# A change to a kernel

A Trainium2 kernel in raw Bass. Each change is traced through the code before it is run; then its result is given, and at the end why.

## The inputs

From the reference program:

~~~python
D_MODEL = 1024
BATCH = 1
SEQ = 512
DEPTH = 2
DEC_BATCH = 8
DEC_SEQ = 16
PAST_LEN = 256
CHUNK = 64
N_EVEN = (DEPTH + 1) // 2
N_ODD = DEPTH // 2
RMS_EPS = 1e-6
LN_EPS = 1e-5
CONF_DIM = 512
CONF_WIDTH = 31
SSD_HEADS = 8
SSD_HEAD_DIM = 64
SSD_DIM = SSD_HEADS * SSD_HEAD_DIM
SSD_STATE = 128
SSD_GROUPS = 2
SSD_CONV = 4
SSD_XBC = SSD_DIM + 2 * SSD_GROUPS * SSD_STATE
SSD_CHUNK = CHUNK
EV_PROJ = 2 * CONF_DIM + SSD_DIM + SSD_XBC + SSD_HEADS
EV_MIX = CONF_DIM + SSD_DIM
SC_DIM = 512
SC_WIDTH = 3
FOX_HEADS = 8
FOX_HEAD_DIM = 64
FOX_DIM = FOX_HEADS * FOX_HEAD_DIM
Q_BLOCK = 128
OD_PROJ = 3 * SC_DIM + 3 * FOX_DIM + FOX_HEADS
OD_MIX = SC_DIM + FOX_DIM
MEM_TOKENS = 256
MEM_HEADS = 4
MEM_HEAD_DIM = 128
MEM_DIM = MEM_HEADS * MEM_HEAD_DIM
FFN_DIM = -(-8 * D_MODEL // (3 * 256)) * 256
kernel_name = 'hybrid_stream_encoder_step'
~~~

The reference program's inputs, by name, type and shape:

~~~text
x_prompt: float32 [1, 512, 1024]
x_sample: float32 [8, 16, 1024]
state_conf_conv: float32 [1, 8, 30, 512]
state_ssd_conv: float32 [1, 8, 3, 1024]
state_ssd: float32 [1, 8, 8, 64, 128]
state_sconv: float32 [1, 8, 2, 512]
cache_fox_k: float32 [1, 8, 256, 8, 64]
cache_fox_v: float32 [1, 8, 256, 8, 64]
cache_fox_logf: float32 [1, 8, 256, 8]
cache_mem_k: float32 [2, 8, 256, 4, 128]
cache_mem_v: float32 [2, 8, 256, 4, 128]
mem_prompt: float32 [1, 256, 1024]
norm_mix_g: float32 [2, 1024]
norm_cross_g: float32 [2, 1024]
norm_mem_g: float32 [2, 1024]
norm_ffn_g: float32 [2, 1024]
ev_w_in: float32 [1, 1024, 2568]
ev_w_out: float32 [1, 1024, 1024]
conf_dw_w: float32 [1, 31, 512]
conf_dw_b: float32 [1, 512]
conf_ln_g: float32 [1, 512]
conf_ln_b: float32 [1, 512]
ssd_conv_w: float32 [1, 4, 1024]
ssd_conv_b: float32 [1, 1024]
ssd_dt_bias: float32 [1, 8]
ssd_a_log: float32 [1, 8]
ssd_d: float32 [1, 8]
ssd_norm_g: float32 [1, 512]
od_w_in: float32 [1, 1024, 3080]
od_w_out: float32 [1, 1024, 1024]
sconv_w: float32 [1, 3, 512]
fox_q_norm_g: float32 [1, 64]
fox_k_norm_g: float32 [1, 64]
fox_f_bias: float32 [1, 8]
xa_wq: float32 [2, 1024, 512]
xa_wk: float32 [2, 1024, 512]
xa_wv: float32 [2, 1024, 512]
xa_wo: float32 [2, 512, 1024]
xa_q_norm_g: float32 [2, 128]
xa_k_norm_g: float32 [2, 128]
ffn_w1: float32 [2, 1024, 2816]
ffn_w3: float32 [2, 1024, 2816]
ffn_w2: float32 [2, 2816, 1024]
~~~

## The kernel

This version passes the check below. Parts that the changes do not touch are left out, as marked.

~~~python
from contextlib import ExitStack
import numpy as np
import concourse.bass as bass
from concourse import mybir
F32 = mybir.dt.float32
F32R = mybir.dt.float32r
BF16 = mybir.dt.bfloat16
ALU = mybir.AluOpType
ACT = mybir.ActivationFunctionType
AX_X = mybir.AxisListType.X
P = 128
D = 1024
KD = D // P
# ... lines 14 to 27 left out
MH, MT = 4, 256
# ... lines 29 to 39 left out
WCH = 2048
LAYERS = 2
# ... lines 42 to 45 left out
for _n, _w in (("ident", P), ("ones", P), ("half", P), ("identb", P // 2), ("cmaskb", P // 2), ("lmaskb", P // 2),
               ("smaskb", P // 2), ("selb", 2 * P), ("hotb", NH), ("d8", NH), ("nd16", P), ("odd", 2),
               ("r16", P), ("m16", STEP)):
    _place(CONST, _n, _w)
EARLY = 2 * P
PAR = {}
for _n, _w in (("wdt", KD * NH), ("wf", KD * NH), ("mix0", KD), ("mix1", KD), ("cross0", KD), ("cross1", KD), ("mem0", KD), ("mem1", KD),
               ("ffn0", KD), ("ffn1", KD), ("cw", 4 * CW), ("cb", 4), ("lng", 4), ("lnb", 4),
               ("xw", KD * XW), ("xb", KD), ("gn", 4), ("sw", 4 * SW), ("fq", 1), ("fk", 1),
               ("xq0", 1), ("xq1", 1), ("xk0", 1), ("xk1", 1), ("dskip", 4),
# ... lines 56 to 62 stand in the diff
               ("odout", 8),
               ("q1", 4), ("xo1", 10), ("xt1", 2), ("wo1", 8)):
# ... lines 65 to 71 stand in the diff
               + [(f"q1.{j}", 1) for j in range(4)] + [("ffn1", 8)]):
    _keys = _n.startswith("mk")
    _a, _m = _a + _c, _m + _keys
    APPLIED[_n] = _a
    if not _n.startswith("cross"):
        NORM.append((_keys, _m if _keys else _a))
# ... lines 78 to 84 stand in the diff
        if _n == "var":
            USED.append(("conv", 3 + max(1, _k)))
        elif _n not in ADDS:
            USED.append(("summed", _s + _k + 1))
        elif _k > ADDS[_n]:
            USED.append(("summed", _s + 2))
        else:
            USED.append(("added", ADDED0[_n] + max(1, _k)))
    _s += {"mean": 1, "var": 1, "gn": 2, "evout": 0, "odout": 0, "wo0": 1, "wo1": 1, "down0": 1}.get(_n, 2 if _n in ADDS else _c)
CHUNKS, CHUNK, PIECE0 = [], {}, {"_": 0}
def _chunks(name, count, width, ends):
    CHUNK[name] = len(CHUNKS)
    CHUNKS.extend(("w_" + name, i, width, ends(i)) for i in range(count))
def _pairs(tile):
    return lambda i: ("tile", TILE0[tile] + 2 * i + 2)
# ... lines 100 to 110 left out
for _p, _n in enumerate(PASSES):
    USES += [("up", PASS0[_p] + _f, _s) for _f in range(_n) for _s in range(2)] + [("down", _p, _j) for _j in range(KD)]
# ... lines 113 to 115 left out
def _cross_ffn(l):
    PIECE0["q" + l] = PIECE0["_"]
    PIECE0["_"] += 4
    _chunks("q" + l, 2, WCH, _pieces("q" + l))
    _chunks("wo" + l, 4, 4 * 256, _pairs("wo" + l))
    for p, n in enumerate(PASSES):
        for f in range(PASS0[p], PASS0[p] + n):
            CHUNK["up" + l, f] = len(CHUNKS)
            CHUNKS.append(("w_up" + l, f, WCH, ("op_low", OPERANDS * int(l) + OPERAND0[f + 1])))
        down = f"down{l}{p}"
# ... lines 126 to 137 stand in the diff
_cross_ffn("0")
for _n, _c in (("cgu", 4), ("gb", 2), ("fqk", 4)):
    if _n == "gb":
        _chunks("fv", 2, WCH, lambda i: ("tile", TILE0["fvb"] + 1))
    PIECE0[_n] = PIECE0["_"]
    PIECE0["_"] += 2 * _c
    _chunks(_n, _c, WCH, _pieces(_n))
_chunks("odout", 4, WCH, _pairs("odout"))
_cross_ffn("1")
def xbc_tile(j):
    return TILE0["xbc"] + j
# ... lines 149 to 169 left out
def build(nc, dram):
    ctx = ExitStack()
    with ctx:
# ... lines 173 to 189 left out
        with nc.sbuf_tensor("ring_split", [P, RING, WCH], F32R) as ring_r:
            pass
        ring = sb("ring", [P, RING, WCH])
# ... lines 193 to 196 left out
        rstd = sb("rstd", [P, 2, T])
        tmp = work[:, 2:4, :]
        mkT = sb("mkT", [P, LAYERS, MH, MT])
# ... lines 200 to 273 left out
        memx = arena[:, scan_room:scan_room + KD * MT].rearrange("p (k m) -> p k m", k=KD)
# ... lines 275 to 277 left out
        memh = arena[:, xbcc_at:xbcc_at + LAYERS * KD * MT].rearrange("p (l k m) -> p l k m", l=LAYERS, k=KD)
# ... lines 279 to 281 left out
        dtb = dt_rows[0:NH]
        mem_eps = r(MT)
# ... lines 284 to 313 left out
        eps_row = mkT[:, 0].rearrange("p a b -> p (a b)")[:, 0:T]
# ... lines 315 to 325 left out
        def caches(pair_at):
            return [(Region(at)(2, MH, MT), Region(at2)(2, 2, 512)) for at, at2 in pair_at]
        CACHE = 2 * MH * MT
# ... lines 329 to 365 left out
            return TILE0["glu"] + n if n < 8 else xbc_tile(n - 8) if n < 16 else z_tile(n - 16)
# ... lines 367 to 400 left out
        wsum = [a.rearrange("p a b -> p (a b)")[:, 512 * i:512 * i + 512].rearrange("p (k n) -> p k n", k=4)
                for a in (mkT[:, 0], mv[:, 0]) for i in range(2)]
        G = [ctx.enter_context(nc.psum_tensor(f"G{i}", [P, 1024], F32)) for i in range(2)]
# ... lines 404 to 453 left out
        stat_read, rstd_ready = sem("stat_read"), sem("rstd_ready")
        applied = sem("applied")
        mk_applied, pool_self = sem("mk_applied"), sem("pool_self")
# ... lines 457 to 459 left out
        dt_abs, dt_log, cs_ready, de_ready = map(sem, ("dt_abs", "dt_log", "cs_ready", "de_ready"))
# ... lines 461 to 487 left out
        def read_wait(eng, n):
            eng.wait_ge(read[n % 2], n // 2 + 1)
# ... lines 490 to 566 left out
        def _(sp):
            sp.dma_start(memx, dram["mem"]).then_inc(mem_in, 16)
            sp.dma_start(const[:, 0:EARLY], dram["const"][:, 0:EARLY]).then_inc(ones_in, 16)
            sp.dma_start(par[:, :], dram["par"]).then_inc(par_in, 16)
            def load(c, idx, free):
                array, _, width, _ = CHUNKS[c]
# ... lines 573 to 575 left out
                sp.dma_start(ring[:, c % RING, 0:width], dram[array][idx].rearrange("a p n -> (a p) n"))\
# ... lines 577 to 587 left out
            def short_conv_states():
                sp.wait_ge(sc_in, 16 * 4)
                for j in range(4):
                    read_wait(sp, TILE0["cgu"] + 2 * j + 1)
# ... lines 592 to 594 left out
            for c in range(2, len(CHUNKS)):
                if c == CHUNK["fqk"]:
                    short_conv_states()
                if c == CHUNK["q0"]:
# ... lines 599 to 612 left out
        def _(pool):
# ... lines 614 to 621 left out
                pool.dma_start(aglu[:, j, CPROMPT:].rearrange("p (r t) -> p r t", r=REQ)[:, :, 0:CW - 1],
                               dram["conf_state"][:, j]).then_inc(pads_in, 16)
            for j in range(KD):
# ... lines 625 to 634 stand in the diff
            def front_low(n):
                pool.wait_ge(front_high, n)
                src, lo = front_piece(n)
                for half, hi in enumerate(front_hi(n)):
# ... lines 639 to 645 stand in the diff
            for j in range(4):
                if j in (1, 2):
                    front_low(2 * j + 2)
                if j < 3:
                    front_low(2 * j + 3)
                read_wait(pool, TILE0["glu"] + 2 * j + 1)
                store(dram["o_conf_p"][:, j], aglu[:, j, SEQ:SEQ + CW - 1], early=True)
# ... lines 653 to 660 stand in the diff
                    pool.wait_ge(early_outs, 16 * EARLY_OUTS)
                    pool.wait_ge(conv, 8 * CW)
                    pool.wait_ge(xbc_done, 1)
                    pool.dma_start(h0T, dram["ssd_state"]).then_inc(state_in, 16)
                read_wait(pool, xbc_tile(j))
# ... lines 666 to 668 left out
            for n in range(18, 20):
                front_low(n)
            stores_landed()
            pool.wait_ge(mk_applied, LAYERS * MH)
            store(dram["o_mk"], mkT[:, :, :, :])
            read_wait(pool, TILE0["mv1"])
            read_wait(pool, TILE0["mv1"] + 1)
# ... lines 676 to 720 left out
            cross_weights(0, TILE0["evout"], TILE0["evout"] + 7)
# ... lines 722 to 733 left out
            for q in range(2, len(PIECES1)):
                if q == 10:
                    read_wait(pool, TILE0["cgu"] + 7)
                    nc.gpsimd.memset(flog[0:FLOG_ROWS], 0.0).then_inc(pool_self, 1)
                    pool.wait_ge(pool_self, LAYERS * MH + 1)
# ... lines 739 to 761 left out
            for c in range(NCH):
                read_wait(pool, fv_tile(c))
# ... lines 764 to 784 left out
        def _(pe):
# ... lines 786 to 795 left out
            def project(n, wslot, col, KT, rhs, cols=256, width=T, normed=None, halfway=None, scaled=None):
                out = begin(n)
                wide = min(512, width)
                for k in range(KT):
# ... lines 800 to 806 left out
                    if width > 512:
                        m = mm(out[:, 512:width], w, rhs(k)[:, 512:width], first, last)
# ... lines 809 to 829 left out
            def stat(k, tiles, ones, width=T, src=None):
# ... lines 831 to 839 left out
                wide = min(512, width)
                m = mm(QF[:, 0:wide], ones, src[:, 0:wide], k == 0, k == tiles - 1)
                if width > 512:
                    m = mm(QF[:, 512:width], ones, src[:, 512:width], k == 0, k == tiles - 1)
# ... lines 844 to 860 left out
            def residual_stat(name, width=T):
                pe.wait_ge(added, ADDED0[name] + KD - 2)
                nready[0] += KD - 1
                stat(0, 2, ones, width, src=rstd[:, nstat[0] % 2, :])
                stat(1, 2, ones, width)
# ... lines 866 to 876 left out
            def narrow_sum(n, n_parts, parts):
                out = begin(n)
                read_wait(pe, n_parts)
# ... lines 880 to 882 left out
            def frame_major(n, lhs, sa, sc, beside):
                out = begin(n)
                for k in range(KD):
                    if k in beside:
                        beside[k]()
# ... lines 888 to 892 left out
            def key_stat(l, j):
                if l == 0:
                    pe.wait_ge(mem_key_eps, j + 1)
                stat(0, 1, ones, MT)
            def memory_keys(l):
                for n in range(4):
                    if n % 2 == 0:
# ... lines 900 to 906 stand in the diff
                        nready[0] += KD - 1
                        stat(0, 2, ones, MT, src=total)
                        pe.wait_ge(sq_ready, KD)
                        for m2 in range(2):
                            fr = slice(m2 * P, (m2 + 1) * P)
                            mm(Q[:, 1, 256 + m2:257 + m2], total[:, fr], ones[:, 0:1], True, False,
                               skip_group_check=True)
                            m = mm(Q[:, 1, 256 + m2:257 + m2], last[:, fr], ones[:, 0:1], False, True,
# ... lines 915 to 928 stand in the diff
                pe.wait_ge(conv_added, adds)
                stat(0, 1, ones, src=rstd[:, nstat[0] % 2, :])
            def front_plain():
                begin(TILE0["glu"])
                out, s = GF[TILE0["glu"] % 2], chunk(CHUNK["glu"])
                for k in range(KD):
                    pe.wait_ge(applied, APPLIED["mix0"] - KD + 1 + k)
# ... lines 936 to 939 left out
            def front_project(n, halfway=None):
# ... lines 941 to 944 left out
                for k in range(KD):
# ... lines 946 to 951 left out
                            m = mm(out[:, fr], w, xs[:, k, fr], k + part == 0, k == KD - 1 and part == 2)
                    if halfway is not None and k == KD // 2 - 1:
# ... lines 954 to 970 stand in the diff
            n = TILE0["tok"]
            out = begin(n)
            pe.wait_ge(const_in, 16)
            pe.wait_ge(de_ready, 1)
            for v in range(2):
                for c in range(NCH):
                    at = (v * NCH + c) * NH
                    nc.tensor.transpose(out[:, at:at + NH], dtb[:, 1 + v, c * P:(c + 1) * P], ident[0:NH, 0:NH])
# ... lines 979 to 1070 left out
            read_wait(pe, z_tile(2))
            read_wait(pe, z_tile(3))
# ... lines 1073 to 1083 left out
            n, s = TILE0["evout"], chunk(CHUNK["evout"])
# ... lines 1085 to 1123 left out
            def cross_and_ffn(l):
# ... lines 1125 to 1134 left out
                def scores(it):
# ... lines 1136 to 1141 left out
                    for sl in range(2):
                        o = S[:, b, sl * MT:(sl + 1) * MT]
                        if it < 8:
                            qt, hh = cross_item(it)
                            hh += sl
                            m = mm(o, xq[l][:, hh, qt * P:(qt + 1) * P], mkT[:, l, hh, :], True, True)
# ... lines 1148 to 1167 left out
                def values(it):
# ... lines 1169 to 1171 left out
                    for sl in range(2):
# ... lines 1173 to 1179 left out
                        for kh in range(2):
                            for e, hp in QUARTERS:
                                at = 64 * e + 32 * hp
                                m = mm(out[at:at + 32, sl * MT:(sl + 1) * MT], xPT[:, b, 2 * sl + kh, at:at + 32],
                                       xcache[l][pair][1][:, e, kh, hp * MT:(hp + 1) * MT], kh == 0, kh == 1,
                                       tile_position=(0, at))
                    m.then_inc(tile_done, 1)
                def run_turns(it):
                    out = begin(TILE0[f"xt{l}"] + it - 8)[:, 512:1024]
                    read_wait(pe, TILE0[f"xo{l}"] + it)
# ... lines 1190 to 1217 left out
                read_wait(pe, TILE0[f"xt{l}"])
                read_wait(pe, TILE0[f"xt{l}"] + 1)
# ... lines 1220 to 1224 left out
                def tile_free(n):
# ... lines 1226 to 1228 left out
                    elif n < 3:
                        read_wait(pe, TILE0[f"wo{l}"] + 6 + n // 2)
# ... lines 1231 to 1481 left out
            read_wait(pe, TILE0["fqk"] + 6)
            read_wait(pe, TILE0["fqk"] + 7)
# ... lines 1484 to 1510 left out
        def _(act):
            nsq, nsum, nstat, nself = [0], [0], [0], [0]
            def A(*a, **k):
                return nc.scalar.activation(*a, **k)
# ... lines 1515 to 1518 left out
            def square(src, width=T):
                if nsq[0] >= 2:
                    how, count = USED[nsq[0] - 2]
                    act.wait_ge({"summed": sq_used, "added": added, "conv": conv_added}[how], count)
                A(sq[:, nsq[0] % 2, 0:width], src, ACT.Square).then_inc(sq_ready, 1)
                nsq[0] += 1
            def sums(tiles):
# ... lines 1526 to 1532 left out
                return rstd[:, m % 2, :]
            def inv_std(tiles, scale, eps=0, width=T):
                r = sums(tiles)[:, 0:width]
                A(r, QF[:, 0:width], ACT.Ln, scale=scale, bias=small[:, eps:eps + 1]).then_inc(stat_read, 1)
                act.wait_ge(stat_read, nstat[0])
                A(r, r, ACT.Exp, scale=-0.5).then_inc(rstd_ready, 1)
            def log_exp_table():
                nc.scalar.preload_act_table_set("natural_log_exp_and_others")
            def residual_inv_std(tiles):
                inv_std(tiles, 1.0 / D)
            def evacuate(dst, n, func=ACT.Copy, width=T, out=G):
                tile_wait(act, n)
                A(dst, out[n % 2][:, 0:width], func).then_inc(read[n % 2], 1)
            def head_norms(dst, n0, tiles, scale, width=T, out=G, after=None, first=None, eps=0, last=None, ahead=None):
                for j in range(tiles):
                    if ahead:
                        ahead(j)
                    evacuate(dst(j), n0 + j, width=width, out=out)
                    if after:
                        after(j)
                    read_wait(act, n0 + j)
                    square(dst(j), width)
                    if first and j == 0:
                        first()
                    if j:
                        inv_std(1, scale, eps, width)
                if last:
                    last()
                inv_std(1, scale, eps, width)
            def high_row(out, j, gain):
                A(out[0][j] if isinstance(out, list) else out[:, 0, j, :], x[:, j, :], ACT.Copy, scale=pr(gain, j)).then_inc(h_hi, 1)
# ... lines 1564 to 1570 left out
            def residual_squares(name, each=None):
                for j in range(KD):
                    read_wait(act, TILE0[name] + j)
                    if each:
                        each(j)
                    square(x[:, j, :])
# ... lines 1577 to 1590 left out
            log_exp_table()
            act.wait_ge(small_ready, 1)
            act.wait_ge(mem_in, 16)
            for k in range(KD):
                square(memx[:, k, :], MT)
            def memory_scales():
                r = sums(2)[:, 0:MT]
                act.wait_ge(mem_tok, 1)
                own(A(mem_rtok[:, :], Q[:, 1, 256:258], ACT.Ln, scale=1.0 / D, bias=small[:, 0:1]))
                A(mem_rtok[:, :], mem_rtok[:, :], ACT.Exp, scale=-0.5)
                A(r, QF[:, 0:MT], ACT.Ln, scale=1.0 / D, bias=small[:, 0:1]).then_inc(stat_read, 1)
                act.wait_ge(stat_read, nstat[0])
                own(A(mem_eps, r, ACT.Exp))
                A(r, r, ACT.Exp, scale=-0.5).then_inc(rstd_ready, 1)
            def memory_values(l, m2):
                if l:
                    evacuate(mv[:, l, m2, :], TILE0[f"mv{l}"] + m2, width=512)
                    return
# ... lines 1609 to 1628 stand in the diff
                if n >= 3:
                    tile_wait(act, front_tile(n - 2))
# ... lines 1631 to 1641 stand in the diff
            front_high_part(2)
            t0 = TILE0["glu"]
            for j in range(4):
                if j >= 2:
                    read_wait(act, t0 + 2 * (j - 2) + 1)
                evacuate(tmp[:, j % 2, :], t0 + 2 * j, ACT.Sigmoid, out=GF)
                if j in (1, 2):
                    front_high_part(2 * j + 2)
                if j < 3:
                    front_high_part(2 * j + 3)
            act.wait_ge(par_in, 16)
            evacuate(dt_parts, TILE0["dtp"])
# ... lines 1654 to 1661 stand in the diff
                tile_wait(act, n)
                a, b = padded(xbcp, j, XW - 1, XPROMPT, XREQ, XW - 1)
                A(a, GF[n % 2][:, 0:SEQ], ACT.Copy)
                A(b, runs(GF[n % 2][:, SEQ:T]), ACT.Copy).then_inc(read[n % 2], 1)
            def xbc_first(j):
                act.wait_ge(conv, 8 * CW)
                if j >= 2:
                    act.wait_ge(xbc_done, j - 1)
                read_wait(act, xbc_tile(j))
                a, b = padded(xbcp, j, 0, XPROMPT, XREQ, 0)
                for out, src in ((S[:, j % 2, :], a), (runs(tmp[:, j % 2, SEQ:T]), b)):
                    ins = A(out, src, ACT.Identity, scale=pr("xw", j * XW), bias=pr("xb", j))
                ins.then_inc(xfirst, 1)
            def xbc_silu(j):
                act.wait_ge(xconv, 2 * (XW - 1) * (j + 1))
                A(xbcc[:, j, 0:SEQ], S[:, j % 2, :], ACT.Silu)
                A(xbcc[:, j, SEQ:T], tmp[:, j % 2, SEQ:T], ACT.Silu).then_inc(xbc_done, 1)
                if j + 2 < KD:
                    xbc_first(j + 2)
            def z_gate(j):
                evacuate(zs[:, j, :], z_tile(j), ACT.Silu, out=GF)
            act.wait_ge(dt_abs, 1)
            own(A(dtb[:, 2, :], dtb[:, 2, :], ACT.Exp, scale=-1.0))
            A(small[0:NH, 3:4], pr("alog", 0, NH), ACT.Exp)
            A(dtb[:, 2, :], dtb[:, 2, :], ACT.Ln, bias=small[0:NH, 2:3]).then_inc(dt_log, 1)
            def conv_mean():
                r = sums(1)
                A(r, QF[:, 0:T], ACT.Copy).then_inc(stat_read, 1)
                act.wait_ge(stat_read, nstat[0])
                A(r, r, ACT.Copy, scale=1.0 / CONF).then_inc(rstd_ready, 1)
            xbc_rows(0)
            front_high_part(10)
            xbc_rows(1)
            front_high_part(11)
            xbc_rows(2)
# ... lines 1697 to 1730 stand in the diff
            tile_wait(act, n)
# ... lines 1732 to 1745 stand in the diff
            RUN = NCH - 1
            def chunk_squares(c):
                fr = slice(c * P, (c + 1) * P)
                act.wait_ge(gated, c + 1)
                A(work[:, :, fr], h[:, 4:8, fr], ACT.Square).then_inc(gn_squared, 1)
            for c in range(NCH):
                act.wait_ge(pm_ready, c)
                for gr in range(2):
                    act.wait_ge(scan_l, 2 * c + gr + 1)
                    A(Lm[:, 4 * gr:4 * gr + 4, :].rearrange("p a b -> p (a b)"), S[:, gr, :], ACT.Exp)\
                        .then_inc(lm_ready, 1)
                if c:
# ... lines 1758 to 1760 left out
                    A(Ee[c % 2].rearrange("p a b -> p (a b)"), scan_E, ACT.Exp).then_inc(ee_ready, 1)
# ... lines 1762 to 1766 left out
                else:
                    for i in range(2):
                        m = A(brun[:, i, :], scan_B, ACT.Copy, scale=cst("odd")[:, i:i + 1])
# ... lines 1770 to 1781 left out
            def evout_high(i):
                c = CHUNK["evout"] + i // 2
                if i >= 4:
                    tile_wait(act, TILE0["evout"] + i - 2)
# ... lines 1786 to 1789 left out
            for gr in range(2):
                inv_std(1, 1.0 / 256)
# ... lines 1792 to 1795 left out
            def cross_and_ffn(l):
                act.wait_ge(outs, 16 * (ODD_OUTS if l else SCAN_OUTS))
                first = NX * l
                def exps(it):
# ... lines 1800 to 1803 left out
                    for sl in range(2):
                        m = A(xP[:, it % 3, sl, :], S[:, b, sl * MT:(sl + 1) * MT], ACT.Exp, scale=SCALE_X,
# ... lines 1806 to 1842 left out
                inv_std(1, 1.0 / D)
# ... lines 1844 to 1913 left out
                for p, n in enumerate(PASSES):
# ... lines 1915 to 1920 left out
                    if last and l == 0:
                        log_exp_table()
                    for j in range(KD):
# ... lines 1924 to 1932 left out
                        if last and l == 0:
                            act.wait_ge(down_read, DOWNS * (l + 1) - KD + j + 1)
                            high_row(hs, j, "mix1")
                            square(x[:, j, :])
# ... lines 1937 to 1944 left out
            residual_squares("evout", lambda j: query_rows(0, "evout", j))
            cross_and_ffn(0)
            def token_scales():
                r = sums(1)
                squared = rstd[:, nstat[0] % 2, :]
                act.wait_ge(rtok_done, 1)
                own(A(rtok[:, 0:NCH], Q[:, 1, 256:256 + NCH], ACT.Ln, scale=1.0 / D, bias=small[:, 0:1]))
                A(rtok[:, 0:NCH], rtok[:, 0:NCH], ACT.Exp, scale=-0.5)
                A(r, QF[:, 0:T], ACT.Ln, scale=1.0 / D, bias=small[:, 0:1]).then_inc(stat_read, 1)
                act.wait_ge(stat_read, nstat[0])
                A(squared, r, ACT.Exp, scale=-1.0)
                own(A(eps_row, r, ACT.Exp))
                A(r, r, ACT.Exp, scale=-0.5).then_inc(rstd_ready, 1)
# ... lines 1958 to 1966 left out
            for j in range(4):
                if j >= 2:
                    read_wait(act, t0 + 2 * (j - 2) + 1)
                evacuate(tmp[:, j % 2, :], t0 + 2 * j, out=GF)
# ... lines 1971 to 1977 left out
            for c in range(NCH):
                if c == NCH - 1:
                    evacuate(f_parts, TILE0["fp"])
                n = fv_tile(c)
                tile_wait(act, n)
                A(fv[:, c, :], G[n % 2][:, 0:512], ACT.Copy, scale=rtok[:, c:c + 1]).then_inc(read[n % 2], 1)
            act.wait_ge(f_abs, 1)
            own(A(fx, fx, ACT.Exp, scale=-1.0))
# ... lines 1986 to 1990 left out
            def fox_exps(it):
# ... lines 1992 to 1995 left out
                for e in range(2):
                    m = A(fP[b][:, e, 0:w], fox_S[b][:, e, 0:w], ACT.Exp, bias=stats[:, b, e:e + 1],
                          accum_out=stats[:, b, 4 + e:5 + e])
                m.then_inc(fox_exp, 1)
            def fqk_splits(j):
                high_part1(14 + j)
                if 1 <= j <= 4:
                    read_wait(act, TILE0["gb"] + j - 1)
# ... lines 2004 to 2033 left out
            for j in range(KD):
                if j < 6:
                    odout_high(j + 2)
                read_wait(act, TILE0["odout"] + j)
                query_rows(1, "odout", j)
                square(x[:, j, :])
            cross_and_ffn(1)
        @block.vector
        def _(dve):
            v = nc.vector
            nself, nnorm, nadd = [0], [0], [0]
# ... lines 2045 to 2048 left out
            def norm(pairs, gain, width=T):
                m = nnorm[0]
                dve.wait_ge(rstd_ready, m + 1)
                for j, (dst, src) in enumerate(pairs):
                    v.scalar_tensor_tensor(out=dst, in0=src, scalar=gain(j), in1=rstd[:, m % 2, 0:width],
                                           op0=ALU.mult, op1=ALU.mult).then_inc(applied, 1)
                nnorm[0] += 1
            def norm_x(name):
                norm([(h[:, k, :], x[:, k, :]) for k in range(KD)], lambda k: pr(name, k))
            def add_residual(name, after=None, total=None, out=G, special={}):
                for j in range(KD):
# ... lines 2060 to 2064 left out
                    add_square(name, j, total=total)
                    if after:
                        after(j)
                add_square(name, KD, total=total)
            def add_square(name, j, width=T, total=None):
                if j < 2:
                    return
                m = nnorm[0]
                total = rstd[:, m % 2, 0:width] if total is None else total
                dve.wait_ge(sq_ready, SQUARE0[name] + j)
                if j == 2:
                    if m >= 2:
                        by_pool, count = NORM[m - 2]
                        dve.wait_ge(mk_applied if by_pool else applied, count)
                    v.tensor_tensor(total, sq[:, 0, 0:width], sq[:, 1, 0:width], ALU.add).then_inc(added, 1)
                else:
                    dve.wait_ge(added, nadd[0])
                    v.tensor_tensor(total, total, sq[:, (j - 1) % 2, 0:width], ALU.add).then_inc(added, 1)
                nadd[0] += 1
# ... lines 2084 to 2108 left out
            for j in range(KD):
                add_square("mem", j, MT)
            def add_key_eps(j):
                at = SQUARE0["mk0"] + j
# ... lines 2113 to 2131 stand in the diff
                    dve.wait_ge(mix_used, k + 1)
                else:
# ... lines 2134 to 2140 stand in the diff
                v.tensor_scalar(dtb[:, 1, :], G[n % 2][0:NH, 0:T], pr("dtb", 0, NH), None, ALU.add)\
                    .then_inc(read[n % 2], 1)
                read_wait(dve, n)
                v.scalar_tensor_tensor(out=dtb[:, 2, :], in0=dtb[:, 1, :], scalar=-1.0, in1=dtb[:, 1, :],
                                       op0=ALU.mult, op1=ALU.max).then_inc(dt_abs, 1)
            def subtract_mean():
                m = nnorm[0]
                dve.wait_ge(rstd_ready, m + 1)
                for k in range(4):
                    v.tensor_tensor(acc[:, k, :], acc[:, k, :], rstd[:, m % 2, :], ALU.subtract)\
                        .then_inc(applied, 1)
                nnorm[0] += 1
            taps_done = [0]
            def conv_taps(count):
                for at in range(taps_done[0], taps_done[0] + count):
                    j, w, i = at // (2 * CW), at % (2 * CW) // 2, at % 2
                    part = (S[:, 0, :], runs(S[:, 1, 0:NS]))[i]
                    out = (acc[:, j, 0:SEQ], runs(acc[:, j, SEQ:T]))[i] if w == CW - 1 else part
                    src = padded(aglu, j, 0, CPROMPT, CREQ, w)[i]
                    tap = pr("cw", j * CW + w)
                    if at >= 2:
                        dve.wait_ge(conv, at - 1)
                    if w == 0:
                        ins = v.tensor_scalar(out, src, tap, pr("cb", j), ALU.mult, ALU.add)
                    else:
                        ins = v.scalar_tensor_tensor(out=out, in0=src, scalar=tap, in1=part,
                                                     op0=ALU.mult, op1=ALU.add)
                    ins.then_inc(conv, 1)
                taps_done[0] += count
            dve.wait_ge(pads_in, 16 * 12)
            dve.wait_ge(small_ready, 3)
            for j in range(4):
                n = TILE0["glu"] + 2 * j
                read_wait(dve, n)
                tile_wait(dve, n + 1)
                a, b = padded(aglu, j, CW - 1, CPROMPT, CREQ, CW - 1)
                v.tensor_tensor(a, tmp[:, j % 2, 0:SEQ], GF[(n + 1) % 2][:, 0:SEQ], ALU.mult)
                v.tensor_tensor(b, runs(tmp[:, j % 2, SEQ:T]), runs(GF[(n + 1) % 2][:, SEQ:T]), ALU.mult)\
                    .then_inc(read[(n + 1) % 2], 1)
# ... lines 2180 to 2185 stand in the diff
                total = rstd[:, m % 2, :]
                dve.wait_ge(mk_applied, NORM[m - 2][1])
                for k in range(1, 4):
# ... lines 2189 to 2194 left out
            def decay_sums():
                dve.wait_ge(ones_in, 16)
                dve.wait_ge(const_in, 16)
                v.tensor_copy(hot[:, 0:NH], cst("d8"))
                v.tensor_scalar(hot[:, NH:2 * NH], cst("d8"), -1.0, None, ALU.mult)
                v.tensor_copy(hot[:, 2 * NH:2 * NH + 1], cst("ones")[:, 0:1])
                v.tensor_copy(hot[:, 2 * NH + 1:2 * NH + 1 + P], cst("nd16"))
                dve.wait_ge(dt_log, 1)
                own(v.scalar_tensor_tensor(out=dtb[:, 1, :], in0=dtb[:, 1, :], scalar=0.0, in1=dtb[:, 2, :],
                                           op0=ALU.max, op1=ALU.add))
                own(v.tensor_scalar(dtb[:, 0, :], dtb[:, 1, :], small[0:NH, 3:4], -1.0, ALU.mult, ALU.mult))
                segments = [(c * P, P) for c in range(4)] + [(SEQ + q * STEP, STEP) for q in range(REQ)]
                for at, w in segments:
                    ins = v.tensor_tensor_scan(out=dtb[:, 3, at:at + w], data0=one.broadcast_to([NH, w]), data1=dtb[:, 0, at:at + w],
                                               initial=0.0, op0=ALU.mult, op1=ALU.add)
                own(ins)
                own(v.tensor_copy(csb[0:NH, :], dtb[:, 3, :]))
                own(v.tensor_tensor(dt_rows[32:32 + NH, 0, :], dtb[:, 3, :], csb[0:NH, :], ALU.subtract))
                own(v.tensor_copy(csb[32:32 + NH, :], dt_rows[32:32 + NH, 0, :]))
                v.tensor_tensor(csb[64:64 + NH, :], dt_rows[32:32 + NH, 0, :], csb[32:32 + NH, :], ALU.subtract)
                v.tensor_copy(csend[:, 0:4], dtb[:, 3, P - 1:SEQ:P])
                own(v.tensor_copy(csend[:, 4:NSEG], dtb[:, 3, SEQ + STEP - 1:T:STEP]))
                v.tensor_tensor(cdiag[:, :, :], csend[:, :].unsqueeze(2).broadcast_to([NH, NSEG, NH]),
                                cst("d8", NH).unsqueeze(1).broadcast_to([NH, NSEG, NH]), ALU.mult)
                for at, w, s0, ns in ((0, P, 0, 4), (SEQ, STEP, 4, REQ)):
                    seg = lambda row: dtb[:, row, at:at + w * ns].rearrange("p (s t) -> p s t", s=ns)
                    ins = v.tensor_tensor(seg(2), seg(3), csend[:, s0:s0 + ns].unsqueeze(2).broadcast_to([NH, ns, w]),
                                          ALU.subtract)
# ... lines 2223 to 2232 stand in the diff
                out = (S[:, j % 2, :], runs(tmp[:, j % 2, SEQ:T]))
                for w in range(1, XW):
# ... lines 2235 to 2242 left out
            m = nnorm[0]
            dve.wait_ge(rstd_ready, m + 1)
            for k in range(4):
                v.tensor_tensor(acc[:, k, :], acc[:, k, :], rstd[:, m % 2, :], ALU.mult).then_inc(applied, 1)
            nnorm[0] += 1
            read_wait(dve, TILE0["tok"])
# ... lines 2249 to 2315 left out
            for gr in range(2):
                norm([(h[:, 4 + 2 * gr + k, :],) * 2 for k in range(2)], lambda k: pr("gn", 2 * gr + k))
            def cross_and_ffn(l):
# ... lines 2319 to 2321 left out
                def request_queries():
                    dve.wait_ge(applied, APPLIED[f"q{l}.3"])
                    for hh in range(MH):
# ... lines 2325 to 2334 left out
                def normalise(it):
# ... lines 2336 to 2342 left out
                    v.tensor_tensor(xP[:, it % 3, :, :], xP[:, it % 3, :, :],
                                    stats[:, b, 6:8].unsqueeze(2).broadcast_to([P, 2, MT]), ALU.mult)\
                        .then_inc(prob_ready, 1)
                def results(it):
# ... lines 2347 to 2355 left out
                    else:
                        b = it % 2
                        dve.wait_ge(prob_ready, first + it + 1)
                        ins = v.tensor_tensor(xov[l][:, b, :, :], o[:, 0:512].rearrange("p (s d) -> p s d", s=2),
                                              stats[:, b, 6:8].unsqueeze(2).broadcast_to([P, 2, MT]), ALU.mult)
# ... lines 2361 to 2421 left out
                m = nnorm[0]
                std = rstd[:, m % 2, :]
                nnorm[0] += 1
                dve.wait_ge(rstd_ready, m + 1)
# ... lines 2426 to 2571 left out
            def evout_rows(j):
                if j == 0:
                    dve.wait_ge(ev_used, 2)
                    evout_low_rows(range(4, 6))
                    tile_wait(dve, TILE0["evout"] + 1)
# ... lines 2577 to 2594 left out
            def forget_sums():
# ... lines 2596 to 2598 left out
                read_wait(dve, n)
# ... lines 2600 to 2615 left out
            def short_conv(j):
                dve.wait_ge(sc_in, 16 * 4)
                read_wait(dve, TILE0["cgu"] + 2 * j + 1)
# ... lines 2619 to 2630 left out
            for j in range(4):
                n = TILE0["cgu"] + 2 * j
                read_wait(dve, n)
                if j == 0:
                    v.memset(cgu[:, :, 0:SW - 1], 0.0)
                    dve.wait_ge(rstd_ready, m + 1)
# ... lines 2637 to 2799 left out
def _weights(w, width=256):
# ... lines 2801 to 2937 left out
~~~

## The check

Each version is built for the chip and then run in the instruction-level simulator with its race detector on. The run must end, and the outputs must be finite and agree with the reference within bounds. A version can fail by a data race, a semaphore race, a deadlock, NaN or inf, wrong values, a read of memory that it has not written, or a refusal by the build. The simulator fills memory that was never written with NaN and refuses most reads of bytes that still belong to an earlier tile.

## Change 1, to the kernel above

~~~diff
--- before.py
+++ after.py
@@ -56,7 +56,7 @@
                ("dtb", 1), ("alog", 1), ("fb", 1)):
     _place(PAR, _n, _w)
 TILE = {}
-for _n, _c in (("mk0", 4), ("mv0", 2), ("glu", 8), ("dtp", 1), ("mk1", 4), ("dt", 1), ("mv1", 2), ("xbc", 8),
+for _n, _c in (("mk0", 4), ("glu", 8), ("dtp", 1), ("mk1", 4), ("dt", 1), ("mv0", 2), ("mv1", 2), ("xbc", 8),
                ("za", 2), ("tok", 1), ("zb", 2), ("evout", 8),
                ("q0", 4), ("xo0", 10), ("xt0", 2), ("wo0", 8),
                ("cgu", 8), ("fva", NCH - 1), ("fp", 1), ("fvb", 1), ("f", 1), ("gb", 4), ("fqk", 8),
@@ -65,7 +65,7 @@
     _place(TILE, _n, _c)
 TILE0 = {k: v[0] for k, v in TILE.items() if k != "_"}
 APPLIED, NORM, _a, _m = {}, [], 0, 0
-for _n, _c in ([("mem", 8)] + [(f"mk0.{j}", 0) for j in range(4)] + [("mix0", 8)] + [(f"mk1.{j}", 0) for j in range(4)]
+for _n, _c in ([("mem", 8), ("mix0", 8)] + [(f"mk{l}.{j}", 0) for l in (1, 0) for j in range(4)]
                + [("mean", 4), ("var", 4), ("gn0", 2), ("gn1", 2), ("cross0", 8)]
                + [(f"q0.{j}", 1) for j in range(4)] + [("ffn0", 8), ("mix1", 8)]
                + [(f"fqk.{j}", 1) for j in range(8)] + [("cross1", 8)]
@@ -78,7 +78,7 @@
 ADDS = {"mem": 6, "x": 6, "evout": 7, "wo0": 7, "down0": 7, "odout": 7, "wo1": 7}
 ADDED0 = dict(zip(ADDS, np.cumsum([0] + list(ADDS.values())).tolist()))
 SQUARE0, USED, _s = {}, [], 0
-for _n, _c in (("mem", 8), ("mk0", 4), ("x", 8), ("mk1", 4), ("mean", 0), ("var", 4), ("gn", 0), ("evout", 8), ("q0", 4), ("wo0", 8),
+for _n, _c in (("mem", 8), ("x", 8), ("mk1", 4), ("mk0", 4), ("mean", 0), ("var", 4), ("gn", 0), ("evout", 8), ("q0", 4), ("wo0", 8),
                ("down0", 8), ("fqk", 8), ("odout", 8), ("q1", 4), ("wo1", 8)):
     SQUARE0[_n] = len(USED)
     for _k in range(_c):
@@ -126,12 +126,13 @@
         PIECE0[down] = PIECE0["_"]
         PIECE0["_"] += KD
         _chunks(down, KD, n * P, _pieces(down, 1))
-def _memory(l):
-    _chunks("mk" + l, 2, WCH, _pairs("mk" + l))
+def _memory_values(l):
     _chunks("mv" + l, 2, WCH, lambda i: ("tile", TILE0["mv" + l] + 2))
-_memory("0")
+_chunks("mk0", 2, WCH, _pairs("mk0"))
 _chunks("glu", 4, WCH, _pairs("glu"))
-_memory("1")
+_chunks("mk1", 2, WCH, _pairs("mk1"))
+_memory_values("0")
+_memory_values("1")
 _chunks("xbc", 4, WCH, _pairs("xbc"))
 _chunks("z", 2, WCH, lambda i: ("tile", TILE0["z" + "ab"[i]] + 2))
 _chunks("evout", 4, WCH, _pairs("evout"))
@@ -625,10 +626,11 @@
                 pool.dma_start(xbcp[:, j, XPROMPT:].rearrange("p (r t) -> p r t", r=REQ)[:, :, 0:XW - 1],
                                dram["xbc_state"][:, j]).then_inc(pads_in, 16)
             def memory_keys(l):
-                for i in range(l * MH, (l + 1) * MH):
-                    key = mkT[:, l, i % MH, :]
-                    pool.wait_ge(rstd_ready, i + (3 if l else 2))
-                    nc.gpsimd.tensor_tensor(key, key, rstd[:, (i + (0 if l else 1)) % 2, 0:MT], ALU.mult).then_inc(pool_self, 1)
+                for j in range(MH):
+                    i = (1 - l) * MH + j
+                    key = mkT[:, l, j, :]
+                    pool.wait_ge(rstd_ready, i + 3)
+                    nc.gpsimd.tensor_tensor(key, key, rstd[:, i % 2, 0:MT], ALU.mult).then_inc(pool_self, 1)
                     pool.wait_ge(pool_self, i + 1)
                     nc.gpsimd.tensor_scalar(key, key, pr(f"xk{l}"), 1.0, ALU.mult, ALU.mult)\
                         .then_inc(mk_applied, 1)
@@ -639,7 +641,6 @@
                     ks = slice(4 * half, 4 * half + 4)
                     ins = nc.gpsimd.tensor_tensor(lo[:, ks], src[:, ks], hi.bitcast(F32), ALU.subtract)
                 ins.then_inc(front_split, 1)
-            memory_keys(0)
             for n in range(1, 3):
                 front_low(n)
             pool.wait_ge(pads_in, 16 * 12)
@@ -653,8 +654,9 @@
                 store(dram["o_conf_s"][:, j], aglu[:, j, CPROMPT:].rearrange(
                     "p (r t) -> p r t", r=REQ)[:, :, STEP:], early=True)
             memory_keys(1)
-            for n in range(8, 10):
-                front_low(n)
+            front_low(8)
+            memory_keys(0)
+            front_low(9)
             for j in range(KD):
                 front_low(10 + j)
                 if j == 6:
@@ -900,7 +902,7 @@
                         s = chunk(CHUNK[f"mk{l}"] + n // 2)
                     project(TILE0[f"mk{l}"] + n, s, n % 2 * P, KD, lambda k: memh[:, l, k, :], width=MT,
                             normed=1 if l and n == 0 else None, scaled=mem_scaled if l == 0 and n == 0 else None)
-                    if l == 0 and n == 1:
+                    if l == 0 and n == 0:
                         total = rstd[:, nstat[0] % 2, :]
                         last = sq[:, 1, :]
                         pe.wait_ge(added, ADDED0["mem"] + KD - 2)
@@ -915,14 +917,14 @@
                                    skip_group_check=True)
                         m.then_inc(mem_tok, 1)
                         stat(1, 2, ones, MT)
-                    if n >= 2 - l:
-                        key_stat(l, n - 2 + l)
+                    if l and n >= 1:
+                        key_stat(l, n - 1)
                 if l:
                     key_stat(l, 3)
             def memory_values(l):
                 sa, sc = chunk(CHUNK[f"mv{l}"]), chunk(CHUNK[f"mv{l}"] + 1)
-                beside = [{}, {}] if l else [{2: lambda: key_stat(0, 2), 5: lambda: key_stat(0, 3)},
-                                             {5: lambda: residual_stat("x")}]
+                beside = [{}, {}] if l else [{2: lambda: key_stat(0, 0), 5: lambda: key_stat(0, 1)},
+                                             {2: lambda: key_stat(0, 2), 5: lambda: key_stat(0, 3)}]
                 for m2 in range(2):
                     frame_major(TILE0[f"mv{l}"] + m2, lambda k: memh[:, l, k, m2 * P:(m2 + 1) * P], sa, sc, beside[m2])
             def conv_stat(adds):
@@ -954,17 +956,18 @@
                         m.then_inc(halfway, 1)
                 m.then_inc(tile_done, 1)
             memory_keys(0)
-            memory_values(0)
+            residual_stat("x")
             front_plain()
             for n in range(1, 8):
                 front_project(n)
             narrow(TILE0["dtp"], "wdt", x_hi[:, :, :].bitcast(F32), h_lo[:, :, :].bitcast(F32))
             memory_keys(1)
             narrow_sum(TILE0["dt"], TILE0["dtp"], dt_parts)
+            memory_values(0)
             memory_values(1)
             for n in range(8, 18):
                 front_project(n)
-                if n == 14:
+                if n == 12:
                     conv_stat(3)
             nready[0] += 4
             conv_stat(6)
@@ -1609,20 +1612,17 @@
                 n = TILE0["mv0"] + m2
                 tile_wait(act, n)
                 A(mv[:, 0, m2, :], G[n % 2][:, 0:512], ACT.Copy, scale=mem_rtok[:, m2:m2 + 1]).then_inc(read[n % 2], 1)
-            for j in range(4):
-                n, key = TILE0["mk0"] + j, mkT[:, 0, j, :]
-                evacuate(key, n, width=MT)
-                if j == 1:
-                    memory_scales()
-                read_wait(act, n)
-                square(key, MT)
-                if j == 2:
-                    inv_std(1, 1.0 / P, 5, MT)
-            for j in range(1, 4):
-                inv_std(1, 1.0 / P, 5, MT)
+            def first_key(j):
+                evacuate(mkT[:, 0, j, :], TILE0["mk0"] + j, width=MT)
+            first_key(0)
+            memory_scales()
             for k in range(KD):
                 act.wait_ge(x_in[k // 2], 16)
                 square(x[:, k, :])
+                if k == 3:
+                    first_key(1)
+            first_key(2)
+            first_key(3)
             def front_high_part(n):
                 c = front_chunk(n)
                 act.wait_ge(chunk_in[c % RING], 16 * (c // RING + 1))
@@ -1631,11 +1631,9 @@
                 for half, hi in enumerate(front_hi(n)):
                     ins = A(hi, front_piece(n)[0][:, 4 * half:4 * half + 4], ACT.Copy)
                 ins.then_inc(front_high, 1)
-            memory_values(0, 0)
+            residual_inv_std(2)
             act.wait_ge(applied, APPLIED["mem"])
             front_high_part(1)
-            residual_inv_std(2)
-            memory_values(0, 1)
             for k in range(KD):
                 act.wait_ge(applied, APPLIED["mix0"] - KD + 1 + k)
                 A(x_hi[:, k, :], h[:, k, :], ACT.Copy).then_inc(mix_high, 1)
@@ -1654,8 +1652,18 @@
             log_exp_table()
             head_norms(lambda j: mkT[:, 1, j, :], TILE0["mk1"], 4, 1.0 / P, MT)
             front_high_part(8)
+            for j in range(2):
+                read_wait(act, TILE0["mk0"] + j)
+                square(mkT[:, 0, j, :], MT)
+            for j in range(2, 4):
+                inv_std(1, 1.0 / P, 5, MT)
+                square(mkT[:, 0, j, :], MT)
+            memory_values(0, 0)
+            for j in range(2):
+                inv_std(1, 1.0 / P, 5, MT)
+            front_high_part(9)
+            memory_values(0, 1)
             memory_values(1, 0)
-            front_high_part(9)
             memory_values(1, 1)
             def xbc_rows(j):
                 n = xbc_tile(j)
@@ -1697,34 +1705,33 @@
             front_high_part(12)
             xbc_rows(3)
             front_high_part(13)
+            xbc_first(0)
+            xbc_first(1)
             xbc_rows(4)
             front_high_part(14)
-            xbc_first(0)
-            xbc_first(1)
+            conv_mean()
             xbc_rows(5)
             front_high_part(15)
+            log_exp_table()
+            act.wait_ge(cs_ready, 1)
+            A(dtb[:, 2, :], dtb[:, 2, :], ACT.Exp, scale=-1.0).then_inc(de_ready, 1)
+            nc.scalar.preload_act_table_set("silu_and_others")
+            xbc_rows(6)
+            front_high_part(16)
             xbc_silu(0)
             xbc_silu(1)
-            conv_mean()
-            xbc_rows(6)
-            front_high_part(16)
-            xbc_silu(2)
             act.wait_ge(applied, APPLIED["mean"])
             for k in range(4):
                 square(acc[:, k, :])
             xbc_rows(7)
             front_high_part(17)
-            xbc_silu(3)
+            xbc_silu(2)
             z_gate(0)
             front_high_part(18)
+            xbc_silu(3)
             xbc_silu(4)
-            log_exp_table()
-            act.wait_ge(cs_ready, 1)
-            A(dtb[:, 2, :], dtb[:, 2, :], ACT.Exp, scale=-1.0).then_inc(de_ready, 1)
-            nc.scalar.preload_act_table_set("silu_and_others")
             z_gate(1)
             front_high_part(19)
-            xbc_silu(5)
             log_exp_table()
             inv_std(1, 1.0 / CONF, eps=1)
             n = TILE0["tok"]
@@ -1732,14 +1739,15 @@
             A(toks[:, :, :, :].rearrange("p a b c -> p (a b c)"), G[n % 2][:, 0:2 * NCH * NH], ACT.Copy)
             A(decay[:, :, :].rearrange("p a b -> p (a b)"), G[n % 2][:, 512:512 + NSEG * NH], ACT.Exp)\
                 .then_inc(read[n % 2], 1)
-            for j in range(6, KD):
+            for j in range(5, 7):
                 xbc_silu(j)
             z_gate(2)
+            xbc_silu(7)
+            z_gate(3)
             act.wait_ge(h_free, 1)
             for k in range(4):
                 act.wait_ge(applied, APPLIED["var"] - 3 + k)
                 A(h[:, k, :], acc[:, k, :], ACT.Silu, scale=pr("lng", k), bias=pr("lnb", k)).then_inc(mixed, 1)
-            z_gate(3)
             log_exp_table()
             act.wait_ge(early_outs, 16 * EARLY_OUTS)
             act.wait_ge(outs, 16 * CONV_OUTS)
@@ -2113,19 +2121,15 @@
                 dve.wait_ge(sq_ready, at + 1)
                 v.scalar_tensor_tensor(out=sq[:, at % 2, 0:MT], in0=mem_eps, scalar=1e-6, in1=sq[:, at % 2, 0:MT],
                                        op0=ALU.mult, op1=ALU.add).then_inc(mem_key_eps, 1)
+            nnorm[0] += 1
+            for j in range(KD):
+                add_square("x", j)
             dve.wait_ge(rstd_ready, 1)
-            add_key_eps(0)
-            add_key_eps(1)
             for k in range(KD):
                 v.scalar_tensor_tensor(out=memh[:, 1, k, :], in0=memx[:, k, :], scalar=pr("mem1", k),
                                        in1=rstd[:, 0, 0:MT], op0=ALU.mult, op1=ALU.mult).then_inc(applied, 1)
-            add_key_eps(2)
-            add_key_eps(3)
-            nnorm[0] += 5
             for i in range(KD // 2):
                 dve.wait_ge(x_in[i], 16)
-            for j in range(KD):
-                add_square("x", j)
             norm_x("mix0")
             for k in range(KD):
                 if k < KD - 1:
@@ -2134,7 +2138,7 @@
                     tile_wait(dve, TILE0["glu"])
                 dve.wait_ge(mix_high, k + 1)
                 v.tensor_tensor(h_lo[:, k, :], h[:, k, :], x_hi[:, k, :].bitcast(F32), ALU.subtract).then_inc(mix_low, 1)
-            nnorm[0] += 4
+            nnorm[0] += 8
             def step_sizes():
                 n = TILE0["dt"]
                 tile_wait(dve, n)
@@ -2180,6 +2184,9 @@
                 read_wait(dve, n + 1)
                 conv_taps(32 if j < 3 else 44)
             step_sizes()
+            for j in range(4):
+                conv_taps(6 if j % 2 else 10)
+                add_key_eps(j)
             conv_taps(8 * CW - taps_done[0])
             def conv_sum(first, ready, part):
                 m = nnorm[0]
@@ -2223,10 +2230,10 @@
                 ins.then_inc(cs_ready, 1)
             done = 0
             for j in range(KD):
-                if j == 3:
+                if j == 0:
+                    decay_sums()
                     subtract_mean()
-                if j == 4:
-                    decay_sums()
+                if j == 2:
                     conv_sum(3, lambda k: dve.wait_ge(sq_ready, 24 + k + 1), lambda k: sq[:, k % 2, :])
                 read_wait(dve, xbc_tile(j))
                 dve.wait_ge(xfirst, j + 1)
~~~

### Trace

1. The diff, in order.
- TILE: mv0 moves after dt. Glu becomes 4-11, dtp 12, mk1 13-16, dt 17, mv0 18-19; mv1 stays 20-21 and xbc 22-29.
- APPLIED/NORM: mem, mix0, mk1.0-3, mk0.0-3, mean, var.
- SQUARE0/USED: mem, x, mk1, mk0. ADDED0 is untouched.
- Chunks: mk0 0-1, glu 2-5, mk1 6-7, mv0 8-9, mv1 10-11, xbc 12-15.
- Pool: `memory_keys(0)` moves behind `front_low(8)`.
- PE: the memory statistic moves to n == 0; mk0 statistics move into the late `memory_values(0)`; `residual_stat("x")` follows mk0; `conv_stat(3)` follows piece 12.
- ACT: first keys, late mk0 squares and scales, reordered xbc, silu and gates.
- DVE: x additions precede memh[:,1]; `add_key_eps` sits among taps; `decay_sums` and `subtract_mean` move to j == 0, the variance sum to j == 2.

2. Do the rstd slots agree? Normalisations are mem 0, mix0 1, mk1 2-5, mk0 6-9, mean 10, var 11. Pool layer 1 has i = 0..3, waits for i+3 = 3..6 and reads slot i%2. Layer 0 has i = 4..7, waits for 7..10 and reads slots 0,1,0,1. DVE advances 1, then 2 after `norm_x`, then `nnorm[0] += 8` gives 10. The mean sum waits for `NORM[8][1]` = 7, which is mk0.2, the last user of slot 0. Agreed.

3. Do the square slots agree? Squares are mem 0-7, x 8-15, mk1 16-19, mk0 20-23, var 24-27; `24 + k + 1` still fits. x square 9 waits for USED[7] = summed 2, after the memory `last` reads. x square 10 waits for added 7, the first x addition. mk0 square 22 waits for summed 9, the first mk0 statistic; variance square 26 waits for conv 4. Each buffer has its consumer's count.

4. Are mkT reads ordered after their ACT writes? Squares 0 and 1 have `read_wait`. Keys 2 and 3 have none beside the square, but `head_norms` waited for mk1 reads: tile 14 needs read[0] >= 8 and tile 15 read[1] >= 8. All eight increments include mk0's. That closes it.

5. Are the PSUM parities sound? Every shifted group moves by two tiles, mv0 by 14, so parities persist. First keys release tiles 0 to 3. `begin(18)` needs mk1.3's read and `begin(19)` needs dt's read. mem_tok is read by ACT before it increments stat_read. The body of `stat` is partly left out.

6. Does the reordered xbc part stall? Mean: PE reaches `conv_stat(3)` after xbc tile 4; ACT has run xbc_rows(4) before `conv_mean`. DVE's `decay_sums` needs only dt_log and constants, so cs_ready arrives. Then subtraction, taps 0 and 1, silu 0 and 1. At j == 2, variance squares 0 and 1 permit conv 4, which permits square 2. The last trips need silu(4) before first(6) and silu(5) before first(7); both occur. Tok depends on neither. No cycle here.

7. Tap totals: 32+32+32+44 = 140, plus 10+6+10+6 = 172, then 248-172 = 76 remain. Each `add_key_eps(j)` waits for sq_ready 21+j. For j = 2 it needs ACT square 22, which needs mk0's first statistic, which needs mem_key_eps 1 only. Consistent by itself.

8. Does weight loading allow ACT to reach square 20? ACT executes
`front_high_part(8)`
before
`square(mkT[:, 0, j, :], MT)`.
Piece 8 is the first xbc piece, taken from chunk 12, and the function begins with
`act.wait_ge(chunk_in[c % RING], 16 * (c // RING + 1))`.
So chunk 12 must have landed first. It takes the slot of chunk 12-RING, whose end is given in CHUNKS.

9. mv0's chunks 8 and 9 end at `TILE0["mv0"] + 2`, which is 20 finished tiles. PE cannot finish tile 18 without `key_stat(0, 0)` at k = 2. That waits for mem_key_eps 1; DVE provides it only after sq_ready 21; square 20 is behind `front_high_part(8)` on ACT. The circle is: ACT on chunk 12, SP on the old slot's release, PE on mem_key_eps, DVE on the ACT square.

10. Which ring depths close that circle? RING 4 needs chunk 8 released, RING 3 chunk 9, and RING 2 chunk 10, an mv1 chunk later still: all stall. RING 5 needs chunk 7 (mk1), and deeper rings need earlier chunks: no stall. In the old order chunks 8 and 9 were mk1, finished before this wait, and mv1's tiles did not wait for an ACT square. The old order therefore runs at any of these depths, as far as this circle goes.

11. RING's value and the release line in `load` are left out. A slot is WCH * 4 = 8192 bytes per partition. Around it, x and h each take 20 KiB if eight rows of T, mkT 8 KiB, mv 8 KiB, aglu about 14 KiB, xbcp about 21 KiB, and the xbcc space 20 KiB, besides acc, work and the split pieces. The Trainium skill gives about 208 KiB usable per partition. That suggests a shallow ring without proving it, since the arena overlaps are hidden.

12. Lifetimes: memh[:,0] lies at the start of the xbcc space and is now read until tile 19. The xbcc writes in `xbc_silu(0)` follow xconv, which follows tile 22, so that order holds. mem_eps and mem_rtok live longer; their neighbours are in omitted lines and nothing printed shows a clash.

13. Counts, slots and parities hold throughout. The one dependency that grew dangerous is ACT waiting for chunk 12 before it provides the square that lets mv0 release its ring slots. With at most four slots it stalls on every schedule, and space pressure points to such a ring. The forecast is a deadlock, with real doubt because RING is unseen.

Verdict before the run: it deadlocks (chance of passing: 45 in 100).

### Result

The version deadlocked.

~~~text
DeadlockException: Deadlock detected!
simulate(): machine quiescent with 29 timeline(s) still parked — deadlock:
  core 0 I-13393: parked on SemWait { wait: SyncWait { sync_type: semaphore, id: 159, ant_name: Some("chunk_in0"), wait_mode: sem_ge_imm, wait_value: Some(64), wait_reg: None }, receive_overhead_ns: 4 }
  core 0 I-16582: parked on SemWait { wait: SyncWait { sync_type: semaphore, id: 174, ant_name: Some("sq_ready"), wait_mode: sem_ge_imm, wait_value: Some(21), wait_reg: None }, receive_overhead_ns: 7 }
  core 0 I-1697: parked on SemWait { wait: SyncWait { sync_type: semaphore, id: 134, ant_name: Some("mem_key_eps"), wait_mode: sem_ge_imm, wait_value: Some(1), wait_reg: None }, receive_overhead_ns: 12 }
[cut]
~~~

## Trying a fix

Steps 8 to 10 found it: the `chunk_in0` wait for 64 is chunk 12 with `RING` 4, `sq_ready` 21 is square 20, `mem_key_eps` 1 is PE's wait. ACT must finish layer 0's statistics before piece 8; `mk_applied` requires Pool's `memory_keys(0)` before `front_low(8)` too. The message is cut.

~~~diff
--- before.py
+++ after.py
@@ -655,6 +655,6 @@
                     "p (r t) -> p r t", r=REQ)[:, :, STEP:], early=True)
             memory_keys(1)
+            memory_keys(0)
             front_low(8)
-            memory_keys(0)
             front_low(9)
             for j in range(KD):
@@ -1652,5 +1652,4 @@
             log_exp_table()
             head_norms(lambda j: mkT[:, 1, j, :], TILE0["mk1"], 4, 1.0 / P, MT)
-            front_high_part(8)
             for j in range(2):
                 read_wait(act, TILE0["mk0"] + j)
@@ -1662,4 +1661,5 @@
             for j in range(2):
                 inv_std(1, 1.0 / P, 5, MT)
+            front_high_part(8)
             front_high_part(9)
             memory_values(0, 1)
~~~

All four squares and scales now precede ACT's wait for chunk 12, so tiles 18 and 19 can finish and release chunks 8 and 9. Pool applies each key before waiting for piece 8, so the rstd slots come free. No count changes. The remaining risk is a fault hidden behind this deadlock: the earlier `decay_sums`, the longer life of `mem_eps`, or the reordered xbc part, whose buffers are partly left out. Chance of passing: 68 in 100.

The patched version passed the check.

The run confirms that the wait is gone in the simulator; the patched version was not run on a chip. The patch cures the fault and keeps the late layer 0 keys. It gives up splitting piece 8 ahead of the mk0 squares on ACT and ahead of layer 0's key scaling on Pool. "ACT must finish layer 0's statistics before piece 8" asks slightly more than the fault does: ACT's last `inv_std` reads the sum that `key_stat(0, 3)` makes within tile 19, and no printed line makes that tile wait for it. The Pool hunk rests on the left-out lines of `sums`, a guess, and no run tested it alone.

## Why change 1 failed

The rule comes from the code's own waits: an engine must not wait for a chunk before it has supplied what frees that chunk's ring slot. In the first kernel ACT ran the layer 0 squares and scales before its first `front_high_part`, so mv0's tiles never depended on work behind a piece. A chip would hang too: the Trainium skill's page on debugging hangs lists unsatisfiable semaphore waits as a cause (not run).

The trace in hindsight. The forecast was right. Steps 8 and 9 decided it: three waits of their circle are in the printed part of the message, while SP's wait for the release of chunk 8's slot is not. Steps 10 and 11 rested on the unseen RING; the space estimate only hinted at its depth, and the value 64 settles it: 12 // 4 + 1 = 4, times 16. Step 10's "The old order therefore runs at any of these depths" was not run beyond that ring. The trace did not follow Pool's `front_low(8)`, which the patched version also moves.

To carry over. When a projection is moved later and its tiles gain a wait on another engine's work, map each later chunk to the chunk whose ring slot it reuses. Then check that no engine waits for the later chunk, directly or through another engine, before supplying what the earlier one's last tile needs.
